# A change to a kernel

A Trainium2 kernel in raw Bass. Each change is traced through the code before it is run; then its result is given, and at the end why.

## The inputs

From the reference program:

~~~python
D_MODEL = 1024
BATCH = 1
SEQ = 512
DEPTH = 2
HEAD_DIM = 64
RET_HEADS = 8
DIL_HEADS = 8
SB_HEADS = D_MODEL // HEAD_DIM
RET_WIDTH = RET_HEADS * HEAD_DIM
DIL_WIDTH = DIL_HEADS * HEAD_DIM
SB_WIDTH = SB_HEADS * HEAD_DIM
HYB_IN = 4 * RET_WIDTH + 3 * DIL_WIDTH
D_FF = 2816
BLOCK = 128
RET_CHUNK = 128
RET_ROPE_THETA = 10000.0
ROPE_THETA = 500000.0
ROPE_DIM = HEAD_DIM // 4
DILATED_PATTERNS = ((128, 1), (512, 4), (2048, 16))
NORM_EPS = 1e-6
GN_EPS = 1e-5
N_EVEN = (DEPTH + 1) // 2
N_ODD = DEPTH // 2
MIX_WIDTH = D_MODEL
POOL_WIDTH = D_MODEL // 2
POOL_WINDOWS = (2, 4, 8, 16)
POOL_GROUPS = len(POOL_WINDOWS)
POOL_GC = POOL_WIDTH // POOL_GROUPS
NSA_HEADS = (MIX_WIDTH - POOL_WIDTH) // HEAD_DIM
KV_GROUPS = 2
HEADS_PER_GROUP = NSA_HEADS // KV_GROUPS
N_BRANCH = 3
CMP_LEN = 32
CMP_STRIDE = 16
SEL_LEN = 64
SEL_TOPN = 16
WINDOW = 512
Q_BLOCK = 128
D_FF_2 = 4 * D_MODEL
ROPE_THETA_2 = 10000.0
EPS = 1e-6
NEG = -1e30
FORCED_SCORE = 1e4
def setup_inputs(seed=0):
    out = dict(first_inputs(seed))
    for name, value in second_inputs(seed + 1).items():
        if name != "x":
            out[name + "_2"] = value
    return out
def setup_inputs(seed=0):
    import zlib
    import numpy as np
    out = dict(_drawn_inputs(seed))
    spreads = {}
    factors = {'ffn1_norm': 3.903,
     'ffn2_norm': 5.185,
     'ret_gn': 6.666,
     'final_norm': 2.67,
     'b_mod_2': 2.736,
     'norm1_2': 6.794,
     'q_norm_2': 8.0,
     'k_norm_2': 8.0}
    for name, (base, spread) in spreads.items():
        noise = np.random.default_rng([zlib.crc32(name.encode()), seed]).standard_normal(out[name].shape)
        drawn = base * np.exp(spread * noise) if base else spread * noise
        out[name] = __import__('jax').numpy.asarray(drawn.astype(out[name].dtype))
    for name, factor in factors.items():
        out[name] = (out[name] * factor).astype(out[name].dtype)
    return out
~~~

## The kernel

This version passes the check below. Parts that the changes do not touch are left out, as marked.

~~~python
from contextlib import ExitStack
import numpy as np
import concourse.bass as bass
from concourse import mybir
P = 128
SEQ = 512
D = 1024
KC = D // P
TB = SEQ // P
HD = 64
DEPTH = 2
D_FF = 2816
# ... lines 13 to 28 left out
PARAM_COLS = {}
# ... lines 30 to 41 left out
NORMS = ["ffn1_0", "mix_0", "ffn2_0", "ffn1_1", "mix_1", "ffn2_1", "final", "n1_0", "n2_0", "n1_1", "n2_1"]
N_PARAM = layout(PARAM_COLS, [
# ... lines 44 to 58 left out
        self.hnorms = 0
        self.order = range(KC)
        self.fresh = False
        self.pending_split = None
# ... lines 63 to 65 left out
        self.deferred = False
# ... lines 67 to 80 left out
        self.mid = None
        self.soon = None
        self.third = None
# ... lines 84 to 90 left out
        self.rewrite = False
# ... lines 92 to 112 left out
def hybrid_stack_kernel(nc, A, out, stop=None):
# ... lines 114 to 176 left out
        for half in range(2):
# ... lines 178 to 187 left out
    with ExitStack() as ctx:
# ... lines 189 to 198 left out
        xT = sb("xT", [P, KC, SEQ])
# ... lines 200 to 218 left out
        params = sb("params", [P, N_PARAM])
# ... lines 220 to 250 left out
        def C(name, lo=0, n=None):
            at, width = CONST_COLS[name]
            return consts[:, at + lo:at + (width if n is None else lo + n)]
        def PR(name, i, n=1):
            at, _ = PARAM_COLS[name]
            return params[:, at + i:at + i + n]
        s = {}
        for name in [
            "in_loaded", "first_loaded", "first_hi", "first_lo", "zeroed", "consts_loaded", "bank_done", "bcast_done", "gate_normed", "norm_chain", "x_final", "x_factor", "w_hi_done",
            "w_lo_done", "slab_used", "evac_act", "evac_dve", "a_hi_done", "a_lo_done", "up_normed", "x_ready",
            "sq_done", "sq_added", "sums_done", "sums_copied", "ssq_done", "rms_done", "rstd_done", "h_full", "u_used", "w_lo_half", "gm_joined", "scaled", "pool_loaded", "h_hi_done", "h_lo_done", "rope_cos",
            "rope_rot", "rope_moved", "rope_sin", "rope_done", "hn_sq", "hn_sum", "hn_ms", "hn_rms", "hn_chain", "hn_bcast",
            "hn_done", "dv_half", "dv_first", "ff_scaled", "bias_col", "dec_loaded", "ret_s", "ret_p", "ret_o", "ret_copy", "ret_mean", "ret_cen", "ret_gate",
            "ret_y", "att_s", "att_max", "att_exp", "att_t", "att_pt", "att_o", "att_rec", "att_r", "att_rc", "att_w",
            "att_y", "sb_z", "sb_abs", "sb_e", "sb_ln", "sb_sp", "sb_msk", "sb_high", "sb_low", "sb_sum",
            "sb_cut", "sb_a", "sb_exp", "sb_o", "sb_y", "pl_sum", "pl_tail", "pl_x", "pl_mm", "gate_t",
# ... lines 267 to 269 left out
            "v_bd",
        ]:
# ... lines 272 to 278 stand in the diff
            if not isinstance(i, int) or i >= 2:
                sp.wait_ge(s["w_lo_done"], i - 1)
            for dst, src in fill(raw[:, e % 2]):
                sp.dma_start(dst, src).then_inc(w_loaded[e % 2], 16)
        def split_hi(eng, i, e):
            eng.wait_ge(w_loaded[e % 2], i * 16 + (32 - 16 * (e % 2)))
            if not isinstance(i, int) or i >= 2:
                eng.wait_ge(s["slab_used"], i - 1)
            eng.copy(w_hi[:, e % 2], raw[:, e % 2]).then_inc(s["w_hi_done"], 1)
        def split_lo(eng, i, e):
            eng.wait_ge(s["w_hi_done"], i + 1)
            eng.tensor_tensor(w_lo[:, e % 2], raw[:, e % 2], w_hi[:, e % 2].bitcast(F32),
                              ALU.subtract).then_inc(s["w_lo_done"], 1)
        def part_hi(eng, i, part, parts):
            if part == 0:
                eng.wait_ge(w_loaded[i % 2], i * 16 + (32 - 16 * (i % 2)))
                eng.wait_ge(s["slab_used"], i - 1)
            cols = slice(part * SLAB // parts, (part + 1) * SLAB // parts)
            ins = eng.copy(w_hi[:, i % 2, cols], raw[:, i % 2, cols])
            if part == parts - 1:
                ins.then_inc(s["w_hi_done"], 1)
        def part_lo(eng, i, part, parts):
            if part == 0:
                eng.wait_ge(s["w_hi_done"], i + 1)
            cols = slice(part * SLAB // parts, (part + 1) * SLAB // parts)
            ins = eng.tensor_tensor(w_lo[:, i % 2, cols], raw[:, i % 2, cols], w_hi[:, i % 2, cols].bitcast(F32), ALU.subtract)
            if part == parts - 1:
                ins.then_inc(s["w_lo_done"], 1)
            return ins
# ... lines 308 to 322 left out
        def proj_piece_T(pe, e, bank, piece, inc, soon=None, soon_at=2):
            wbuf, hbuf = (w_hi, w_lo), (h_hi, h_lo)
            for k in range(KC):
                for n, (a, b) in enumerate(THREE):
                    at = k * 256 + piece * P
                    mm = pe.matmul(ps[:, bank], wbuf[a][:, e % 2, at:at + P], hbuf[b][:, k],
                                   start=(k == 0 and n == 0), stop=(k == KC - 1 and n == 2))
                if k == soon_at and soon:
                    soon()
            if inc:
                mm.then_inc(s["slab_used"], 1)
        def keep_warm(pe, bank, n=1):
            for _ in range(n):
                pe.matmul(ps[:, bank], h_hi[:, 7, 0:P], h_hi[:, 7], start=True, stop=True)
        def pe_sums(pe, c, j):
            pe.wait_ge(s["sq_done"], c.sq + (4, 4, 6, 8)[j])
            for o in range(2):
                mm = pe.matmul(ps[qk_rows(o), 1], PR("ones", 0, HD), act[:, 2 * j + o], start=(j == 0), stop=(j == 3),
                               skip_group_check=True)
            if j == 3:
                mm.then_inc(s["sums_done"], 1)
                c.sq += KC
        def pe_added_means(pe, c):
            c.added += 1
            pe.wait_ge(s["sq_added"], 3 * c.added)
            for b in range(TB):
                mm = pe.matmul(ps[:, 0, b:b + 1], act[:, 0, b * P:(b + 1) * P], PR("col_d", 3, 1),
                               start=(b == 0), stop=(b == TB - 1), skip_group_check=True)
            mm.then_inc(s["ssq_done"], 1)
            c.sq += KC
        def pe_two_means(pe, c, i):
            pe.wait_ge(s["sq_done"], c.sq + i + 1)
# ... lines 355 to 360 left out
        def pe_fold(pe, c, col, n):
            c.folds += 1
            pe.wait_ge(s["sums_copied"], c.folds)
            for b in range(TB):
                mm = pe.matmul(ps[:, 0, n * b:n * b + n], rstd[:, b * P:(b + 1) * P], PR("col_d", col, n),
                               start=(b == 0), stop=(b == TB - 1), skip_group_check=True)
            mm.then_inc(s["ssq_done"], 1)
        def pe_bcast(pe, c, of=rcol, bank=1, chain=6):
            c.chain += chain
            if c.norm == 1:
                pe.wait_ge(s["consts_loaded"], 16)
            pe.wait_ge(s["norm_chain"], c.chain)
            for b in range(TB):
                mm = pe.transpose(ps[:, bank, b * P:(b + 1) * P], of[:, b:b + 1].to_broadcast([P, P]), C("ident"))
            mm.then_inc(s["bcast_done"], 1)
        def pe_first_proj(pe, c):
            first = c.norm == 1
            if first:
                pe.wait_ge(s["first_lo"], 1)
            else:
                pe.wait_ge(s["w_lo_done"], c.slab + 1)
# ... lines 382 to 388 stand in the diff
                        mm = pe.matmul(ps[:, bank + piece], wbuf[a][:, c.slab % 2, at:at + P], hbuf[b][:, k],
                                       start=(i == 0 and n == 0), stop=(i == KC - 1 and n == 2))
                if i == KC - 1:
                    mm.then_inc(s["slab_used"], 1)
                elif not c.deferred and not c.rewrite:
                    mm.then_inc(s["u_used"], 1)
            for i, k in enumerate(c.order):
                if first and i == KC // 2:
                    pe.wait_ge(s["w_lo_done"], 1)
                chunk(i, k)
                if c.deferred:
                    pass
                elif c.kinds == 2:
# ... lines 402 to 404 left out
                    elif i == 5:
                        pe_bcast(pe, c, r_both, 1, 7)
                elif i == 1:
                    for j in range(4):
                        pe_sums(pe, c, j)
                elif i == 2:
# ... lines 411 to 426 stand in the diff
            c.slab += 1
            c.proj += 1
            if c.deferred:
                return 1
            c.hnorms += 1
            c.rewrite = True
# ... lines 433 to 435 left out
            for i, k in enumerate(c.order):
                chunk(i, k)
                if i == 2 and c.kinds == 2:
                    pe_bcast(pe, c, rcol, 3, 6)
            c.rewrite = False
# ... lines 441 to 445 left out
        def pe_proj(pe, c, n, kind):
# ... lines 447 to 457 left out
            s0, q0 = c.slab, c.proj
            def first_by_piece():
                bank = 4 + 2 * (q0 % 2)
                pe.wait_ge(s["w_lo_half"], c.rewrites)
                pe.wait_ge(s["scaled"], 2 * c.rewrites - 1)
                proj_piece_T(pe, s0, bank, 0, False, lambda: pe.wait_ge(s["w_lo_done"], s0 + 1), 3)
                pe.wait_ge(s["scaled"], 2 * c.rewrites)
                proj_piece_T(pe, s0, bank + 1, 1, True)
            def step(j, e):
                if c.by_piece:
                    c.by_piece = False
                    first_by_piece()
                    return
                pe.wait_ge(s["w_lo_done"], j + (s0 + 1))
                if not isinstance(j, int) or q0 + j >= 2:
                    pe.wait_ge(s["evac_act"], j + (q0 - 1))
                    pe.wait_ge(s["evac_dve"], j + (q0 - 1))
                bank = 4 + 2 * ((q0 + e) % 2)
                if kind == "G":
                    wbuf, hbuf = (w_hi, w_lo), (h_hi, h_lo)
                    for k in range(KC):
                        for m, (a, b) in enumerate(THREE):
                            mm = pe.matmul(ps[0:24, bank], wbuf[a][:, (s0 + e) % 2, k * 256:k * 256 + 24], hbuf[b][:, k],
                                           start=(k == 0 and m == 0), stop=(k == KC - 1 and m == 2))
                    mm.then_inc(s["slab_used"], 1)
                    return
                if kind == "T":
                    soon, c.soon = c.soon, None
                    proj_piece_T(pe, s0 + e, bank, 0, False, soon)
# ... lines 487 to 493 stand in the diff
                for t in range(TB):
                    o = ps[:, bank + t // 2, (t % 2) * 256:(t % 2) * 256 + width]
                    for k in range(KC):
                        for m, (a, b) in enumerate(THREE):
                            mm = pe.matmul(o, hbuf[b][:, k, t * P:(t + 1) * P],
                                           wbuf[a][:, (s0 + e) % 2, k * 256:k * 256 + width],
                                           start=(k == 0 and m == 0), stop=(k == KC - 1 and m == 2))
                    if t == 0 and c.mid:
                        c.mid()
                        c.mid = None
                    elif t == 1 and c.soon:
                        c.soon()
                        c.soon = None
                    elif t == 2 and c.third:
                        c.third()
                        c.third = None
                mm.then_inc(s["slab_used"], 1)
            lo = 0
            if q0 < 2:
                for j in range(2 - q0):
                    step(j, j)
                lo = 2 - q0
            elif (c.soon or begins_early) and n > 1:
                step(0, 0)
                lo = 1
# ... lines 519 to 523 left out
        def dense_T(pe, c, n):
            for _ in range(n):
# ... lines 526 to 528 left out
                bank = 4 + 2 * (c.proj % 2)
# ... lines 530 to 541 left out
        def pe_next_half(pe, c):
            wbuf, hbuf = (w_hi, w_lo), (h_hi, h_lo)
            for j, kind in enumerate("TTVVTT"):
                pe.wait_ge(s["w_lo_done"], c.slab + 1)
                e = c.slab % 2
                for part in range(2):
                    p = 2 * j + part
                    bank = 6 + p % 2
# ... lines 550 to 556 left out
                    for t in (0,) if kind == "T" else (2 * part, 2 * part + 1):
                        for k in range(KC):
                            for m, (a, b) in enumerate(THREE):
                                first, final = k == 0 and m == 0, k == KC - 1 and m == 2
# ... lines 561 to 568 left out
                                if ticks == 48:
                                    mm.then_inc(s["slab_used" if part else "nh_mm"], 1)
# ... lines 571 to 573 left out
        def advance(fill, n):
            for _ in range(n):
                next(fill, None)
# ... lines 577 to 633 left out
        def half_unit(spec, d):
            lo, per = spec["fill"]
# ... lines 636 to 644 left out
        def pe_outp_stick(pe, c, products):
# ... lines 646 to 658 left out
            for d in c.order:
                mm = products(0, 1, d, False, True)
                mm.then_inc(s["slab_used" if d == c.order[-1] else "bank_done"], 1)
# ... lines 662 to 664 left out
        def pe_outp(pe, c, n, after="act"):
            s0, r0 = c.slab, c.outp
# ... lines 667 to 674 left out
            def begin(j):
                pe.wait_ge(s["w_lo_done"], j + (s0 + 1))
# ... lines 677 to 705 left out
            def step(j, e):
                begin(j)
                for half in range(2):
                    for d in range(KC):
                        mm = products(e, half, d, False, False)
                mm.then_inc(s["slab_used"], 1)
            first_then_pairs(pe, 1, n - 1, step)
            begin(n - 1)
            for d in update_order(c):
                products(n - 1, 0, d, False, False)
                mm = products(n - 1, 1, d, False, True)
                mm.then_inc(s["slab_used" if d == update_order(c)[-1] else "bank_done"], 1)
# ... lines 718 to 722 left out
        def beside_proj(eng, c, n, last, step_work, split, a_split=None):
            s0, q0 = c.slab, c.proj
            def step(j, e, more, after=False):
                now = (lambda: split(eng, j + (s0 + 2), s0 + e)) if more else None
                step_work(j, e, 4 + 2 * ((q0 + e) % 2), None if after else now)
                if after and more:
                    now()
# ... lines 730 to 736 stand in the diff
                step(n - 1, n - 1, not last, True)
            c.slab += n
# ... lines 739 to 744 left out
        def a_split_hi(eng, c, j, e, ahead=0):
# ... lines 746 to 758 left out
        def a_split_lo(eng, c, j, e, ahead=0):
# ... lines 760 to 765 left out
        def beside_outp(eng, c, n, last, split, a_split, begun):
            s0 = c.slab
# ... lines 768 to 777 left out
            s0, s1 = c.slab, c.slab + n
            def step(j, e, more, ahead):
                eng.wait_ge(s["slab_used"], j + (s0 + 1))
                if ahead:
                    a_split(eng, c, j + 2, e)
                if more:
                    split(eng, j + (s0 + 2), s0 + e)
# ... lines 785 to 814 left out
        def dve_turn(eng, c, xs, cos, sin, tmp, moved=m_two):
# ... lines 816 to 853 left out
        def dve_hn_factor(eng, c, m, w, col, upto=None, eps=EPS):
            c.hnb += 1
            ms, y, u = (hn_s[0:m, a, 0:w] for a in range(3))
            eng.wait_ge(s["hn_sum"], c.hnb if upto is None else upto)
# ... lines 858 to 906 left out
        def pe_attention(pe, c, spec, beside=None, begun=False, ahead=None):
            n = 4 * len(spec["pairs"])
            lo, per = spec["fill"]
# ... lines 910 to 954 left out
        def act_exp(eng, c, spec, i, heads=range(2)):
# ... lines 956 to 964 left out
        def act_attention(eng, c, spec, hook, begun=False):
            n = 4 * len(spec["pairs"])
            parts = spec["parts"]
            for i in range(-1, n + 1):
# ... lines 969 to 989 left out
                part = i - half_unit(spec, 3)
# ... lines 991 to 1008 left out
        def dve_attention(eng, c, spec, hook, gain, begun=False):
            n = 4 * len(spec["pairs"])
            n_mm = c.oq // 4 * 3
            for i in range(n + 2):
# ... lines 1013 to 1046 left out
                part = i - half_unit(spec, 3) - spec["parts"] - 1
# ... lines 1048 to 1067 left out
        def link(eng, ins, also=None):
            name = "dve_chain" if eng is nc.vector or "Vector" in type(eng).__name__ else "act_chain"
            if also is not None:
# ... lines 1071 to 1075 left out
        def _(sp):
# ... lines 1077 to 1079 left out
            def load_x(part):
                ks = slice(X_PARTS[part], X_PARTS[part + 1])
                sp.dma_start(xT[:, ks], A["xT"][:, ks]).then_inc(x_loaded[part], 16)
            w0, off0 = phases[1][2][0][1:]
            for half, landed in enumerate((s["first_loaded"], w_loaded[0])):
                ks = slice(4 * half, 4 * half + 4)
                for a in range(2):
                    sp.dma_start(raw[:, 0].rearrange("p (k n) -> p k n", n=256)[:, ks, a * P:(a + 1) * P],
# ... lines 1088 to 1102 stand in the diff
            decays_asked = False
            for pi, ph in enumerate(phases):
                if ph[0] == "proj":
# ... lines 1106 to 1129 left out
                elif ph[0] in ("nsa", "dilated") or ph[:2] == ("stick", 1):
# ... lines 1131 to 1137 left out
                    if ph[0] == "nsa":
                        sp.wait_ge(s["x_final"], KC)
                        sp.wait_ge(s["scaled"], 2 * (ph[1] + 1))
                        sp.dma_start(pool_w, A["pool_w_2"][ph[1]].rearrange("g c d -> c g d")).then_inc(s["pool_loaded"], 16)
                        sp.wait_ge(s["rope_moved"], 64 * (8 + 3 * (ph[1] + 1)))
# ... lines 1143 to 1158 left out
                elif ph[0] == "rope" and not decays_asked:
                    decays_asked = True
                    sp.wait_ge(s["x_ready"], KC * sum(q[0] == "outp" for q in phases[:pi]))
                    sp.dma_start(scr[:, 0:8], A["decays"].rearrange("h p t -> p h t")).then_inc(s["dec_loaded"], 16)
                elif ph[0] == "nsa_pre" and ph[2] == 1:
                    l = ph[1]
                    before = phases[:pi]
                    sp.wait_ge(s["x_ready"], KC * sum(q[0] == "outp" for q in before))
                    for g in range(2):
                        rows_g = slice(g * HD, g * HD + HD)
                        sp.dma_start(scr[rows_g, 4:12].rearrange("p a t -> p (a t)").rearrange("p (b l o) -> p b l o", b=2, l=CMP_LEN),
                                     A["cmp_w1_2"][l].rearrange("b (l d) o -> d b l o", d=HD)).then_inc(s["cm_w"], 16)
                        sp.dma_start(w2[rows_g], A["cmp_w2_2"][l].rearrange("b d o -> d b o")).then_inc(s["cm_w"], 16)
            outs = sum(ph[0] == "outp" for ph in phases)
            for i, d in enumerate(last_order):
                sp.wait_ge(s["x_ready"], KC * (outs - 1) + i + 1)
                sp.dma_start(out[:, d], xT[:, d]).then_inc(s["stored"], 16)
            sp.wait_ge(s["stored"], 16 * KC)
# ... lines 1177 to 1206 left out
        def slab_rope(c, j):
            bank = 4 + 2 * ((c.proj - 1) % 2)
# ... lines 1209 to 1254 left out
        def nh_ended(step):
            first = 0 if step == 0 else nh_ticks(step - 1, True)
# ... lines 1257 to 1280 left out
        def beside_projection(eng, c, ph, last, split, mine, name, next_ph=None, only=None):
            for i in range(len(ph[2])) if only is None else [only]:
                eng.wait_ge(s["slab_used"], c.slab + 1)
                bank = 4 + 2 * (c.proj % 2)
# ... lines 1285 to 1293 left out
                if ph[0] == "projG":
                    if mine == 0:
                        eng.copy(gates_T, ps[0:24, bank]).then_inc(s[name], 1)
# ... lines 1297 to 1310 left out
                elif c.first_scaled:
                    l = c.rewrites - 1
                    eng.wait_ge(s["bias_col"], 16)
                    for piece in range(2):
                        dst, _ = evac_projection(ph, i, bank, piece)
# ... lines 1316 to 1341 left out
                if c.factor and mine == 0:
                    eng.wait_ge(s["bcast_done"], c.bcasts)
                    eng.copy(rstd[:, :], ps[:, 3]).then_inc(s["x_factor"], 1)
# ... lines 1345 to 1354 left out
            eng.wait_ge(s["evac_dve"], c.proj)
        @block.tensor
# ... lines 1357 to 1365 stand in the diff
                    c.hnorms += 1
                    c.deferred = is_deferred(ph)
                    c.fresh = True
                    c.kinds = 1 if ph[3] is None else 2
# ... lines 1370 to 1413 left out
                elif ph[0] == "group_norm":
# ... lines 1415 to 1425 left out
                    elif step == 2:
                        def mid():
# ... lines 1428 to 1431 left out
                        def soon():
                            pe_hn_sum(pe, c, [nbuf[:, 0], nbuf[:, 1]], 0)
                        def third():
# ... lines 1435 to 1459 left out
                elif ph[0] == "stick":
                    half = ph[1]
                    u0 = 16 * half
                    q_at, k_at, v_of, _ = sb_homes(half)
                    if half == 0:
                        pe.wait_ge(s["evac_act"], c.proj - 2)
                        pe.wait_ge(s["evac_dve"], c.proj - 2)
                        next_half = pe_next_half(pe, c)
# ... lines 1468 to 1510 left out
                    def sb_o(v):
                        u = u0 + v
                        pair, J = sb_unit(u)
                        pe.wait_ge(s["sb_cut"], 2 * (u + 1))
# ... lines 1515 to 1526 left out
                    for v in range(17):
                        if half and v == 0:
                            advance(next_half, 24)
                        if v + ahead < 16:
                            sb_z(v + ahead)
                        if v < 16:
                            if half == 0:
# ... lines 1534 to 1541 stand in the diff
                                advance(out_half, 6)
                            sb_a(v)
# ... lines 1544 to 1550 stand in the diff
                                advance(out_half, 6)
                        if v:
                            sb_o(v - 1)
# ... lines 1554 to 1596 left out
                elif ph[0] == "nsa_pre":
# ... lines 1598 to 1608 left out
                    if step == 1:
                        pe.wait_ge(s["x_factor"], 1)
# ... lines 1611 to 1661 left out
        def _(eng):
# ... lines 1663 to 1665 left out
            eng.wait_ge(s["first_loaded"], 32)
            eng.copy(w_hi[:, 0, half], raw[:, 0, half]).then_inc(s["first_hi"], 1)
            eng.wait_ge(s["in_loaded"], 16)
            c.pending_split = lambda: split_hi(eng, 1, 1)
            for pi, ph in enumerate(phases):
                last = pi == last_slabs
                if ph[0] == "norm":
                    n = c.norm
                    c.deferred = is_deferred(ph)
                    c.mod = ph[2] if c.deferred else None
                    if ph[3] is not None:
# ... lines 1677 to 1679 left out
                    for i, k in enumerate(c.order):
                        if c.outs:
                            eng.wait_ge(s["x_ready"], KC * (c.outs - 1) + i + 1)
                        elif i in X_PARTS:
                            if i == X_PARTS[2]:
                                eng.wait_ge(w_loaded[0], 32)
# ... lines 1686 to 1696 stand in the diff
                    if ph[3] is not None:
                        eng.wait_ge(s["norm_chain"], c.chain + 2)
                        eng.activation(small[:, 52:56], small[:, 48:52], ACT.Sqrt).then_inc(s["rms_done"], 1)
                        c.chain += 7
                    eng.wait_ge(s["norm_chain"], c.chain + 1)
                    eng.activation(small[:, 52:56], small[:, 48:52], ACT.Sqrt).then_inc(s["rms_done"], 1)
                    c.chain += 6
                    eng.wait_ge(s["bcast_done"], c.bcasts + 1)
                    eng.copy(rstd[:, :], ps[:, 1]).then_inc(s["rstd_done"], 1)
                    c.rstds += 1
                    if not c.deferred:
                        c.hnorms += 1
# ... lines 1709 to 1726 left out
                elif ph[0] == "proj":
                    def work(j, e, bank, split):
# ... lines 1729 to 1733 left out
                        if ph[1] == "swiglu":
                            eng.wait_ge(s["gate_normed"], j + (c.proj - c.relus + 1))
# ... lines 1736 to 1745 left out
                            split()
                    n = len(ph[2])
                    c0 = ph[2][0][2] // P
# ... lines 1749 to 1754 stand in the diff
                    if ph[1] == "swiglu":
                        c.swiglus += n
                    else:
                        c.ffs += n
                elif ph[0] == "outp":
                    if pi + 1 < len(phases) and phases[pi + 1][0] in ("norm", "mods"):
                        eng.preload_act_table_set("sqrt_and_others")
                    beside_outp(eng, c, ph[3], last, split_hi, last_y_hi if ph[5] == "stick" else a_split_hi, ph[5])
# ... lines 1763 to 1765 left out
                    if c.pending_split and phases[pi + 1:] and phases[pi + 1][0] == "proj":
                        c.pending_split()
                        c.pending_split = None
# ... lines 1769 to 1777 left out
                elif ph[0] == "group_norm":
# ... lines 1779 to 1783 left out
                    if step in (0, 1):
                        if step == 1:
                            eng.wait_ge(s["hn_sum"], 1)
                        for i in range(2):
                            g = 2 * step + i
                            eng.wait_ge(s["ret_cen"], g + 1)
                            eng.activation(nbuf[:, i], act[:, g], ACT.Square).then_inc(s["hn_sq"], 1)
# ... lines 1791 to 1821 left out
                elif ph[0] == "stick":
                    half = ph[1]
                    u0, s0 = 16 * half, c.slab
# ... lines 1825 to 1828 left out
                    def sb_logs(v):
# ... lines 1830 to 1834 left out
                        if half and J == 3 and v == 4:
                            eng.wait_ge(s["slab_used"], s0)
# ... lines 1837 to 1865 left out
                    for v in range(16):
# ... lines 1867 to 1870 left out
                        if half == 0:
                            for p in nh_ended(v):
                                if 4 <= p < 8:
                                    if p == 4:
                                        eng.wait_ge(s["mod_row"], 16 * DEPTH * 6)
                                    if p % 2:
                                        eng.wait_ge(s["slab_used"], s0 + p // 2 + 1)
# ... lines 1878 to 1882 left out
                                                      ps[:, 6 + p % 2, b * 256:(b + 1) * 256], rcol[:, t:t + 1])
                                    ins.then_inc(s["nh_v"], 1)
# ... lines 1885 to 1894 stand in the diff
                                split_hi(eng, s0 + 2, s0)
                            if v == 9:
# ... lines 1897 to 1899 left out
                            if v == 12:
                                split_hi(eng, s0 + 3, s0 + 1)
# ... lines 1902 to 1908 left out
                elif ph[0] == "nsa":
# ... lines 1910 to 1924 left out
                    for j in range(2):
                        eng.wait_ge(s["cb_mix"], 4 * l + 2 * order.index(1) + j + 1)
# ... lines 1927 to 1939 left out
                elif ph[0] == "nsa_pre":
                    l, step = ph[1:]
                    def squares(chunk):
                        eng.wait_ge(s["evac_act"], c.proj)
                        eng.wait_ge(s["evac_dve"], c.proj)
                        for i in range(2):
                            eng.activation(nbuf[:, i], act[:, chunk + i], ACT.Square).then_inc(s["hn_sq"], 1)
# ... lines 1947 to 1963 left out
                    elif step == 3:
# ... lines 1965 to 1968 left out
                        eng.activation(k_cmp[:, 1, 0:N_CMP], ps[:, 2, 64:64 + N_CMP], ACT.Square).then_inc(s["hn_sq"], 1)
# ... lines 1970 to 1975 left out
                            eng.copy(k_cmp[(1 - g) * HD:(2 - g) * HD, 1, 0:N_CMP],
                                     k_cmp[g * HD:(g + 1) * HD, 0, 0:N_CMP]).then_inc(s["kd_copy"], 1)
# ... lines 1978 to 1984 stand in the diff
                    dst = m_in[:, k % 2, 0:width]
                    if rows_of > 1:
# ... lines 1987 to 2025 left out
            for g in range(DEPTH * 6):
                l, part = g // 6, g % 6
# ... lines 2028 to 2072 left out
            eng.wait_ge(s["consts_loaded"], 16)
# ... lines 2074 to 2117 left out
        def _(eng):
            c = Cursor()
            eng.memset(nbuf[:, 0], 0.0).then_inc(s["zeroed"], 1)
            half = slice(0, SLAB // 2)
            eng.wait_ge(s["first_hi"], 1)
            eng.tensor_tensor(w_lo[:, 0, half], raw[:, 0, half], w_hi[:, 0, half].bitcast(F32), ALU.subtract
                              ).then_inc(s["first_lo"], 1)
            eng.wait_ge(s["in_loaded"], 16)
# ... lines 2126 to 2133 left out
            for pi, ph in enumerate(phases):
                last = pi == last_slabs
                if ph[0] == "norm":
# ... lines 2137 to 2149 left out
                    def low(i, k):
                        eng.wait_ge(s["h_hi_done"], KC * c.hnorms + i + 1)
                        eng.scalar_tensor_tensor(h_lo[:, k], xT[:, k], norm_gain(ph, k), h_hi[:, k].bitcast(F32),
                                                 ALU.mult, ALU.subtract).then_inc(s["h_lo_done"], 1)
                    for i, k in enumerate(c.order):
# ... lines 2155 to 2158 left out
                        if n == 0 and i == X_PARTS[2] + 1:
                            eng.wait_ge(s["w_hi_done"], 1)
                            rest = slice(SLAB // 2, SLAB)
                            eng.tensor_tensor(w_lo[:, 0, rest], raw[:, 0, rest], w_hi[:, 0, rest].bitcast(F32),
# ... lines 2163 to 2169 stand in the diff
                            eng.tensor_tensor(act[:, 0:half], act[:, 0:half], act[:, half:2 * half], ALU.add
                                              ).then_inc(s["sq_added"], 1)
# ... lines 2172 to 2177 stand in the diff
                    ms, y, u, ss = (small[:, 48 + 4 * a:52 + 4 * a] for a in range(4))
                    def factor(to):
                        c.roots += 1
                        eng.wait_ge(s["rms_done"], c.roots)
                        link(eng, eng.reciprocal(y, y), "norm_chain")
                        link(eng, eng.tensor_tensor(u, ms, y, ALU.mult), "norm_chain")
                        link(eng, eng.tensor_tensor(u, u, y, ALU.mult), "norm_chain")
                        link(eng, eng.tensor_scalar(u, u, -0.5, 1.5, ALU.mult, ALU.add), "norm_chain")
                        link(eng, eng.tensor_tensor(to, y, u, ALU.mult), "norm_chain")
                    eng.wait_ge(s["ssq_done"], n + 1)
                    if ph[3] is None:
                        link(eng, eng.tensor_scalar(ms, ps[:, 0, 0:TB], EPS, None, ALU.add), "norm_chain")
# ... lines 2190 to 2195 stand in the diff
                        link(eng, eng.tensor_scalar(ss, means[:, 0], EPS, EPS, ALU.add, ALU.mult), "norm_chain")
                        link(eng, eng.tensor_tensor(ms, ss, means[:, 1], ALU.add), "norm_chain")
                        factor(r_both)
                        link(eng, eng.tensor_scalar(ms, means[:, 0], EPS, None, ALU.add), "norm_chain")
                        factor(rcol[:, :])
                        c.bcasts += 1
                    if not c.deferred:
                        c.hnorms += 1
                        m = c.hnorms
                        l, part = ph[2]
# ... lines 2206 to 2208 left out
                        def full(i):
                            k = c.order[i]
                            if i >= 2:
                                eng.wait_ge(s["h_lo_done"], KC * m + i - 1)
                            eng.scalar_tensor_tensor(nbuf[:, i % 2], xT[:, k], gmod[:, l, part // 3, k:k + 1], rstd[:, :],
                                                     ALU.mult, ALU.mult).then_inc(s["h_full"], 1)
                        def low(i):
# ... lines 2216 to 2218 left out
                            eng.scalar_tensor_tensor(h_lo[:, k], nbuf[:, i % 2], mods[:, at:at + 1],
                                                     h_hi[:, k].bitcast(F32), ALU.add, ALU.subtract
                                                     ).then_inc(s["h_lo_done"], 1)
# ... lines 2222 to 2226 left out
                        if ph[3] is not None:
                            def final(half, gain=ph[3] * KC):
                                eng.wait_ge(s["x_factor"], 1)
                                for k in range(4 * half, 4 * half + 4):
                                    eng.scalar_tensor_tensor(xT[:, k], xT[:, k], PR("norms", gain + k), rstd[:, :],
                                                             ALU.mult, ALU.mult).then_inc(s["x_final"], 1)
# ... lines 2233 to 2235 left out
                elif ph[0] == "proj":
                    def work(j, e, bank, split):
# ... lines 2238 to 2240 left out
                        if ph[1] == "swiglu":
                            eng.wait_ge(s["slab_used"], j + (c.slab + 1))
                            eng.tensor_tensor(st[:, 0:SEQ], ps[:, bank], rstd[:, :], ALU.mult).then_inc(s["gate_normed"], 1)
                            eng.tensor_tensor(st[:, SEQ:], ps[:, bank + 1], rstd[:, :], ALU.mult).then_inc(s["up_normed"], 1)
# ... lines 2245 to 2250 left out
                        else:
                            eng.wait_ge(s["slab_used"], j + (c.slab + 1))
                            eng.tensor_tensor(st[:, 0:SEQ], ps[:, bank], rstd[:, :], ALU.mult)
                            eng.tensor_tensor(st[:, SEQ:], ps[:, bank + 1], rstd[:, :], ALU.mult).then_inc(s["ff_scaled"], 1)
# ... lines 2255 to 2269 left out
                elif ph[0] == "outp":
# ... lines 2271 to 2276 left out
                    def update(i, ph=ph, order=c.order, base=base, slabs=c.slab):
# ... lines 2278 to 2283 left out
                        if i < KC - 1:
                            eng.wait_ge(s["bank_done"], base + i + 1)
# ... lines 2286 to 2380 left out
                elif ph[0] == "stick":
                    half = ph[1]
                    u0, s0 = 16 * half, c.slab
                    q_at, k_at, _, y_at = sb_homes(1)
# ... lines 2385 to 2411 left out
                    def sb_cut(v):
                        u = u0 + v
                        for o in range(2):
                            eng.wait_ge(s["sb_exp"], 2 * u + o + 1)
                            w = sb_w(u, o, P)
                            eng.tensor_tensor(w, w, C("strict"), ALU.min).then_inc(s["sb_cut"], 1)
# ... lines 2418 to 2430 left out
                    def next_half_T(p):
                        if p % 2:
                            eng.wait_ge(s["slab_used"], (s0 - 6 if half else s0) + p // 2 + 1)
                        else:
                            eng.wait_ge(s["nh_mm"], p // 2 + 1)
                        at = q_at + p if p < 4 else k_at + p - 8
                        eng.scalar_tensor_tensor(act[:, at], ps[:, 6 + p % 2], HD ** -0.5 if p < 4 else 1.0, rstd[:, :],
                                                 ALU.mult, ALU.mult).then_inc(s["nh_t"], 1)
                    def out_part(d):
                        if d % 4 == 3:
                            eng.wait_ge(s["slab_used"], s0 + d // 4 + 1)
                        else:
                            eng.wait_ge(s["oq_mm"], c.oq // 4 * 3 + d // 4 * 3 + d % 4 + 1)
                        eng.scalar_tensor_tensor(xT[:, d], ps[:, 7], 1.0, xT[:, d], ALU.mult, ALU.add
                                                 ).then_inc(s["oq_x"], 1)
                    def out_more(d):
                        if d == KC - 1:
                            eng.wait_ge(s["slab_used"], s0 + 3)
                        else:
                            eng.wait_ge(s["om_mm"], d + 1)
                        eng.scalar_tensor_tensor(xT[:, d], ps[:, 7], 1.0, xT[:, d], ALU.mult, ALU.add
                                                 ).then_inc(s["om_x"], 1)
                    for v in range(ahead):
                        sb_softplus(v)
# ... lines 2455 to 2471 stand in the diff
                        if v % 4 == 0 and v:
                            sb_y((u0 + v) // 4 - 1)
                        if v < 16 and half == 0:
                            for p in nh_ended(v):
                                if p < 4 or p >= 8:
                                    next_half_T(p)
# ... lines 2478 to 2485 stand in the diff
                                    eng.wait_ge(s["sb_y"], 4)
                                    eng.tensor_tensor(h_lo[:, 4 + g], act[:, g], h_hi[:, 4 + g].bitcast(F32), ALU.subtract
                                                      ).then_inc(s["oq_lo"], 1)
                            if v == 7:
                                split_lo(eng, s0 + 2, s0)
# ... lines 2491 to 2495 left out
                            if v == 13:
                                split_lo(eng, s0 + 3, s0 + 1)
# ... lines 2498 to 2506 left out
                elif ph[0] == "nsa":
# ... lines 2508 to 2538 left out
                    for j in range(2):
                        eng.wait_ge(s["cb_mix"], 4 * l + 2 * mix_order(c).index(0) + j + 1)
# ... lines 2541 to 2568 left out
                    eng.wait_ge(s["x_final"], KC)
# ... lines 2570 to 2712 left out
def kernel(**inputs):
# ... lines 2714 to 2717 left out
    A = {n: nc.dram_tensor(f"in_{n}", a.shape, mybir.dt.from_np(a.dtype), kind="ExternalInput").ap()
# ... lines 2719 to 2723 left out
~~~

## The check

Each version is built for the chip and then run in the instruction-level simulator with its race detector on. The run must end, and the outputs must be finite and agree with the reference within bounds. A version can fail by a data race, a semaphore race, a deadlock, NaN or inf, wrong values, a read of memory that it has not written, or a refusal by the build. The simulator fills memory that was never written with NaN and refuses most reads of bytes that still belong to an earlier tile. The race detector takes semaphore waits and drains, with what follows from them, as order. Queue order serves between TensorE's matmuls and transposes, except in the row-tile case below; on another engine it does not order a compute instruction's write after an earlier compute instruction's read, whatever the distance. It also counts as data races, when nothing orders them, two engines on one PSUM bank and 32-partition quadrant, reads included; two matmuls from different row tiles of one tiling mode into one bank and quadrant; and two Pool instructions in which different Q7 cores both read or both write the same 16 partitions, the cores being counted from each operand's start partition. A wait on an engine's compute instruction covers its earlier compute instructions. Most reads of SBUF or PSUM bytes last written under another tensor's name are refused, padding included.

## Change 1, to the kernel above

~~~diff
--- before.py
+++ after.py
@@ -272,7 +272,8 @@
             s[name] = sem(name)
         w_loaded = [sem("w_loaded_even"), sem("w_loaded_odd")]
         x_loaded = [sem("x_loaded_0"), sem("x_loaded_1"), sem("x_loaded_2"), sem("x_loaded_3")]
-        X_PARTS = (0, 1, 3, 5, KC)
+        X_PARTS = (0, 1, 2, 4, KC)
+        N_GAINS = len(NORMS) * KC
         sem_mod_even, sem_mod_odd = sem("mod_loaded_even"), sem("mod_loaded_odd")
         block = ctx.enter_context(nc.Block())
         def load_slab(sp, i, e, fill):
@@ -382,7 +383,7 @@
             def chunk(i, k):
                 bank = 4 + 2 * (c.proj % 2)
                 wbuf, hbuf = (w_hi, w_lo), (h_hi, h_lo)
-                pe.wait_ge(s["h_lo_done"], KC * (c.hnorms - 1) + (i if c.rewrite else max(i, 1)) + 1)
+                pe.wait_ge(s["h_lo_done"], KC * (c.hnorms - 1) + (i if c.rewrite or first else max(i, 1)) + 1)
                 for piece in range(2):
                     at = k * 256 + piece * P
                     for n, (a, b) in enumerate(THREE):
@@ -411,16 +412,14 @@
                     pe_fold(pe, c, 0, 1)
                 elif i == 4:
                     pe_bcast(pe, c)
-                if first and i == 4:
-                    for j in range(3):
-                        pe_sums(pe, c, j)
-                elif first and i == 7:
-                    pe_sums(pe, c, 3)
-                elif c.deferred and not first and i == 7:
+                if c.deferred and not first and i == 7:
                     pe_added_means(pe, c)
             if first:
-                c.soon = lambda: pe_fold(pe, c, 0, 1)
-                c.mid = lambda: pe_bcast(pe, c)
+                def means():
+                    pe.wait_ge(s["in_loaded"], 32)
+                    pe_added_means(pe, c)
+                c.mid = means
+                c.third = lambda: pe_bcast(pe, c)
             elif c.deferred:
                 c.soon = lambda: pe_bcast(pe, c)
             c.fresh = False
@@ -487,7 +486,8 @@
                     if c.mid:
                         c.mid()
                         c.mid = None
-                    proj_piece_T(pe, s0 + e, bank + 1, 1, True)
+                    third, c.third = c.third, None
+                    proj_piece_T(pe, s0 + e, bank + 1, 1, True, third, 3)
                     return
                 width = 256
                 wbuf, hbuf = (w_hi, w_lo), (h_hi, h_lo)
@@ -730,7 +730,7 @@
             if a_split is None:
                 run_steps(eng, c, n, last, step)
             else:
-                step(0, 0, True)
+                step(0, 0, s0 > 0)
                 first_then_pairs(eng, 1, n - 1, lambda j, e: step(j, e, True))
                 a_split(eng, c, 0, 0, n)
                 a_split(eng, c, 1, 1, n)
@@ -1088,15 +1088,16 @@
                                  rows(w0)[:, ks, a * off0:a * off0 + P]).then_inc(landed, 16)
                 load_x(2 * half)
                 if half == 0:
-                    sp.dma_start(params[:, :], A["params"]).then_inc(s["in_loaded"], 16)
+                    sp.dma_start(params[:, 0:N_GAINS], A["params"][:, 0:N_GAINS]).then_inc(s["in_loaded"], 16)
                 load_x(2 * half + 1)
+            sp.dma_start(params[:, N_GAINS:], A["params"][:, N_GAINS:]).then_inc(s["in_loaded"], 16)
             def load(n, fill):
                 s0 = c.slab
-                lo = min(max(0, 2 - s0), n)
+                lo = min(max(0, 3 - s0), n)
                 for j in range(lo):
                     if s0 + j > 0:
                         load_slab(sp, s0 + j, s0 + j, lambda dst: fill(dst, j))
-                    if s0 + j == 1:
+                    if s0 + j == 2:
                         sp.dma_start(consts[:, :], A["consts"]).then_inc(s["consts_loaded"], 16)
                 first_then_pairs(sp, lo, n, lambda j, e: load_slab(sp, j + s0, s0 + e, lambda dst: fill(dst, j)))
                 c.slab += n
@@ -1357,9 +1358,8 @@
         def _(pe):
             c = Cursor()
             pe.wait_ge(s["zeroed"], 1)
-            for _ in range(7):
+            for _ in range(5):
                 pe.matmul(ps[:, 2], nbuf[:, 0, 0:P], nbuf[:, 0], start=True, stop=True)
-            pe.wait_ge(s["in_loaded"], 16)
             for ph in phases:
                 if ph[0] == "norm":
                     c.norm += 1
@@ -1534,8 +1534,8 @@
                                 if v == 0:
                                     wait_projections(pe, c)
                                 advance(next_half, 39 if v == 0 else 7)
-                            elif v == 1:
-                                advance(next_half, 12)
+                            elif v in (1, 2):
+                                advance(next_half, 12 - 3 * v)
                             elif v >= 12:
                                 advance(out_more, 6)
                             elif v >= 4:
@@ -1544,7 +1544,7 @@
                             if half == 0:
                                 advance(next_half, 6)
                             elif v == 0:
-                                advance(next_half, 12)
+                                advance(next_half, 9)
                             elif v >= 12:
                                 advance(out_more, 6)
                             elif v >= 4:
@@ -1686,11 +1686,14 @@
                                 eng.copy(w_hi[:, 0, SLAB // 2:], raw[:, 0, SLAB // 2:]).then_inc(s["w_hi_done"], 1)
                             eng.wait_ge(x_loaded[X_PARTS.index(i)], 16)
                         eng.mul(h_hi[:, k], xT[:, k], norm_gain(ph, k)).then_inc(s["h_hi_done"], 1)
-                        eng.activation(act[:, i], xT[:, k], ACT.Square).then_inc(s["sq_done"], 1)
+                        if n:
+                            eng.activation(act[:, i], xT[:, k], ACT.Square).then_inc(s["sq_done"], 1)
                     if c.pending_split:
                         c.pending_split()
                     c.pending_split = None
-                    if n == 0 or not c.deferred and ph[3] is None:
+                    if n == 0:
+                        split_hi(eng, 2, 2)
+                    if not c.deferred and ph[3] is None:
                         c.folds += 1
                         eng.wait_ge(s["sums_done"], c.folds)
                         eng.copy(rstd[:, :], ps[:, 1]).then_inc(s["sums_copied"], 1)
@@ -1749,6 +1752,7 @@
                     if c.mod:
                         eng.wait_ge(s["bias_col"], 16 * (3 + 4 * c.mod[0] + 2 * (c0 // FF2_HALF)))
                     if c.proj == 0:
+                        eng.wait_ge(s["in_loaded"], 32)
                         eng.activation(c_act[:, :], PR("c", 0, KC), ACT.Silu).then_inc(s["mod_silu"], 1)
                     c.relus = c.proj - c.swiglus
                     beside_proj(eng, c, n, last, work, split_hi, a_split_hi)
@@ -1885,10 +1889,11 @@
                                 if p % 2:
                                     split_hi(eng, s0 + p // 2 + 2, s0 + p // 2)
                         else:
-                            if v == 1:
+                            if v in (4, 5):
+                                for part in (2 * v - 8, 2 * v - 7):
+                                    part_hi(eng, s0 + 1, part, 4)
+                            if v in (2, 3):
                                 eng.wait_ge(s["slab_used"], s0)
-                                split_hi(eng, s0 + 1, s0 + 1)
-                            if v in (2, 3):
                                 for g in (2 * v - 4, 2 * v - 3):
                                     eng.copy(h_hi[:, 4 + g], act[:, g]).then_inc(s["oq_hi"], 1)
                             if v == 7:
@@ -1978,7 +1983,11 @@
         @block.gpsimd
         def _(eng):
             loaded = [sem_mod_even, sem_mod_odd]
-            eng.wait_ge(s["in_loaded"], 16)
+            for k in range(KC):
+                if k in X_PARTS:
+                    eng.wait_ge(x_loaded[X_PARTS.index(k)], 16)
+                eng.tensor_tensor(act[:, k], xT[:, k], xT[:, k], ALU.mult).then_inc(s["sq_done"], 1)
+            eng.wait_ge(s["in_loaded"], 32)
             eng.wait_ge(s["mod_silu"], 1)
             def accumulate(g, src, col, width=D, rows_of=1, quiet=None):
                 def load_rows(k):
@@ -2163,7 +2172,10 @@
                                               ALU.subtract).then_inc(s["w_lo_done"], 1)
                     low(KC - 1, c.order[KC - 1])
                     c.pending = None
-                    if c.deferred and n:
+                    if n == 0:
+                        c.pending_split()
+                        c.pending_split = None
+                    if c.deferred:
                         eng.wait_ge(s["sq_done"], c.sq + KC)
                         for half in (4, 2, 1):
                             c.added += 1
@@ -2172,6 +2184,8 @@
                             if half > 1:
                                 eng.wait_ge(s["sq_added"], c.added)
                     c.sq += KC
+                    if n == 0:
+                        split_lo(eng, 2, 2)
                     if c.pending_split:
                         c.pending_split()
                     c.pending_split = None
@@ -2190,6 +2204,7 @@
                         factor(rcol[:, :])
                         if n == 0:
                             eng.wait_ge(s["consts_loaded"], 16)
+                            eng.wait_ge(s["in_loaded"], 32)
                         c.bcasts += 1
                     else:
                         means = ps[:, 0, 0:2 * TB].rearrange("p (b a) -> p a b", a=2)
@@ -2455,17 +2470,18 @@
                     c.base = 12 * half
                     for v in range(17):
                         if half:
-                            if v < 2:
-                                next_half_T(10 + v)
+                            if v in (0, 3):
+                                next_half_T(10 + v // 3)
                             for d in om_ended(v, 0):
                                 out_more(d)
                         if v + ahead < 16:
                             sb_softplus(v + ahead)
                         if v < 16:
-                            sb_cut(v)
                             if half:
                                 for d in oq_ended(v, 1):
                                     out_part(d)
+                            sb_cut(v)
+                            if half:
                                 for d in om_ended(v, 1):
                                     out_more(d)
                             sb_low(v + 1)
@@ -2478,8 +2494,9 @@
                                 if p % 2:
                                     split_lo(eng, s0 + p // 2 + 2, s0 + p // 2)
                         elif v < 16:
-                            if v == 1:
-                                split_lo(eng, s0 + 1, s0 + 1)
+                            if v in (5, 6):
+                                for part in (2 * v - 10, 2 * v - 9):
+                                    part_lo(eng, s0 + 1, part, 4)
                             if v in (2, 3):
                                 for g in (2 * v - 4, 2 * v - 3):
                                     eng.wait_ge(s["oq_hi"], 4 * (c.oq // KC) + g + 1)
~~~

### Trace

1. The hunks in order:
   - X_PARTS becomes (0,1,2,4,8); N_GAINS = 11*8 = 88.
   - `chunk` waits h_lo_done per i on the first norm.
   - First norm on PE: pe_sums and pe_fold give way to pe_added_means (c.mid) and pe_bcast (c.third).
   - The T step runs `third` inside piece 1.
   - beside_proj's `step(0, 0, s0 > 0)`.
   - SP: params arrive in two DMAs, both on in_loaded; three slabs load up front; consts follow slab 2.
   - PE: 5 warm matmuls, and no in_loaded wait.
   - Stick on PE: next_half quotas.
   - Act: no squares at n == 0, and split_hi(2,2).
   - Act: in_loaded 32 before Silu.
   - Act stick: slab s0+1 split in quarters at v = 4, 5.
   - Pool: squares into act[:, k], then in_loaded 32.
   - DVE: pending split, adds at n == 0, split_lo(2,2), in_loaded 32.
   - DVE stick: next_half_T at v = 0, 3; out_part before sb_cut; part_lo at v = 5, 6.

2. X parts. load_x(0..3) brings chunks 0, 1, 2-3 and 4-7, each on its own x_loaded. Act waits `i in X_PARTS` at 0,1,2,4, and w_loaded[0] 32 at i = 2. DVE splits the rest of slab 0 at i = 3, after w_hi_done 1. PE needs w_lo_done 1 at i = 4. No cycle: DVE's wait depends on Act's i = 2 only.

3. `chunk` for the first norm: h_lo_done >= i+1 instead of max(i,1)+1, with c.hnorms = 1. DVE produces h_lo in order, so i = 0 waits for 1. This is the exact chunk read, and the wait closes it.

4. First-norm squares. Does anything else count sq_done at n = 0? Act's Square is under `if n:`, and Pool adds 8. DVE waits sq_done >= 0+8, then adds with halves 4, 2, 1, with c.added reaching 3. PE's c.added = 1 waits sq_added 3, then reads act[:, 0] and `PR("col_d", 3, 1)` of params. PE's c.sq rises by 8 in pe_added_means, DVE's by 8 at its tail. Folds: PE no longer folds for the first norm; Act's copy is now only under `not c.deferred and ph[3] is None`, so both counts drop by one if the first norm is deferred, which the old `n == 0 or` implies. The counts agree.

5. Pool operands: act and xT are SBUF, all from partition 0, and each core stays on its own 16 partitions. Pool's read of xT is ordered before later xT updates by sq_done through DVE. Act's later overwrites of act follow the factor chain. This closes.

6. Slabs 1 and 2. `lo = min(3, n)`; j = 1 loads raw[1], and j = 2 has i = 2, so it waits w_lo_done >= 1, when raw[0] is consumed. w_loaded[0] reaches 64, and split_hi(2,2) waits 2*16+32 = 64. Wait values 32 and 64 are separated, because slab 2 is issued only after w_lo_done 1, itself after Act's 32. split_hi(2,2) waits slab_used >= 1, the end of PE's first projection. Could this lock? PE's first projection needs only h_lo, first_lo and w_lo_done 1. DVE runs the pending split (w_hi_done 2), the adds, then split_lo(2,2) after w_hi_done 3; PE reaches slab_used 1 without them. Then PE's piece 0 needs w_lo_done 2, mid needs sq_added 3, third needs norm_chain 6. DVE needs ssq_done from mid and rms_done from Act, which follows split_hi(2,2). No cycle. `step(0,0,False)` skips slab 2's duplicate split; j = 1 splits slab 3, so each is split once.

7. Consts are issued after slab 2's wait on w_lo_done 1; pe_bcast waits consts_loaded 16 at c.norm == 1. Closed.

8. Params. SP issues `sp.dma_start(params[:, 0:N_GAINS], ...).then_inc(s["in_loaded"], 16)`, then load_x(1), the second half of slab 0, load_x(2), load_x(3), and then `params[:, N_GAINS:]` with the same `in_loaded`, 16. Is there an SP wait between the two? The printed loop has none among its shown lines; line 1088 onward runs straight through to the second DMA, and SP does not wait for a DMA to land.
   Consumers: Act `eng.wait_ge(s["in_loaded"], 16)` before its loop, and DVE the same; both remain. PE mid, Act Silu, Pool and DVE wait for 32.
   The total 32 is safe. Is 16 safe? The Trainium skill's DMA page says each DMA's 16 is made of increments by up to 16 engines finishing independently, that completion is not FIFO per issuing engine, and that with two DMAs in flight on one semaphore a wait for the first's count can be met by early increments of the second. So in_loaded = 16 may hold, say, 12 from the gains DMA and 4 from the rest, while gain columns on some partitions are still absent. Act then multiplies xT by `norm_gain(ph, k)`.

9. Does another wait order the second DMA after the 16-wait? Act's wait of 16 follows first_loaded 32 and the first copy, but SP waits for none of Act's semaphores before the second params DMA; the first such wait is w_lo_done 1 in load_slab(2), which comes after it. The old code had a single DMA on in_loaded, so 16 was its whole count. The x parts have one semaphore each. Thus the 16-waits can be met by different increments on every schedule.

10. Stick half 1. PE quotas: 24 + 9 (second call at v = 0) + 9 (v = 1) + 6 (v = 2) = 48, against 24+12+12 before. DVE takes piece 10 at v = 0 after nh_mm, and piece 11 at v = 3 after slab_used, issued by PE at v = 2. Act's slab s0+1 parts: part 0 waits w_loaded and slab_used >= s0, and the last part increments w_hi_done once; DVE's part_lo mirrors it. Four quarters at (4,5) and (5,6) cover parts 0..3. out_part now precedes sb_cut(v), but its PE products come before sb_o(v), the reader of that cut. out_half's own waits are left out; nothing printed there fails.

11. Weighing: the deadlock, counting and act-buffer questions close. The one open fault is the pair of unordered DMAs on in_loaded against the waits for 16 on Act and DVE, met at the start of the kernel. The data-race reading of the same fault follows from the semaphore one, so the forecast is a semaphore race on in_loaded.

Verdict before the run: it fails with a semaphore race (chance of passing: 20 in 100).

### Result

The version failed with a semaphore race.

~~~text
SemaphoreRace: Activation (I-10754) waits for semaphore $100 in_loaded >= 16, which can be met by SP (I-95) (incremented it to 16) and also by SP (I-101) (incremented it to 32): on hardware the wait may pass after either.
~~~

## Trying a fix

Steps 8 and 9 found it: Activation (I-10754) is Act's wait for `in_loaded` 16, SP (I-95) the gains DMA, SP (I-101) the DMA of `params[:, N_GAINS:]`. An SP wait between the two orders the second increment and also mends DVE's wait, without another semaphore.

~~~diff
--- before.py
+++ after.py
@@ -1091,4 +1091,5 @@
                     sp.dma_start(params[:, 0:N_GAINS], A["params"][:, 0:N_GAINS]).then_inc(s["in_loaded"], 16)
                 load_x(2 * half + 1)
+            sp.wait_ge(s["in_loaded"], 16)
             sp.dma_start(params[:, N_GAINS:], A["params"][:, N_GAINS:]).then_inc(s["in_loaded"], 16)
             def load(n, fill):
~~~

SP now issues the second `params` DMA only after the gains DMA has brought `in_loaded` to 16, so its increment follows those that Act and DVE count. Waits for 32 still see both. The gains DMA depends on no other engine, so no cycle arises. The slab loads behind the wait start later. The remaining risk is a second fault in the moved squares or the stick schedule, parts of which are left out. Chance of passing: 80 in 100.

The patched version passed the check.

The run confirms that the wait before the second `params` DMA clears the race and that no second fault shows in the simulator; the patched version was not run on a chip. It cures the fault with more order than needed: the two `params` DMAs can no longer be in flight together, and SP's later slab loads queue behind the wait. A semaphore of its own for the second DMA would keep that overlap.

## Why change 1 failed

The message says that Activation's wait for 16 can be met by either `params` DMA. The Trainium skill's DMA page gives the reason: up to 16 engines post a completion separately, and two DMAs in flight on one semaphore let a wait pass before the first has fully landed. A chip could be harmed too, since Activation's `eng.mul(..., norm_gain(ph, k))` could read gains that have not arrived; that corruption is not run. Before the change, a single DMA on `in_loaded` gave the protection.

The trace in hindsight. The trace's forecast was right, and steps 8 and 9 decided it. One detail is wrong: step 9 counts `w_lo_done` among Activation's semaphores, though DVE raises it; that wait still comes after the second `params` DMA, so the conclusion stands. Recounted, 32 + 32 = 64 for slab 2, 24 + 9 + 9 + 6 = 48 for the next_half quota, and 32 in total on `in_loaded` all hold. Step 10 rested partly on left-out lines (`out_half`'s own waits), and step 5 did not quote the later writers of `act`. The patched version keeps those parts unchanged and passes in the simulator, which tests them only as a whole, since no hunk was run alone. The message names Activation; DVE's equal wait for 16 is exposed by the same rule, since nothing orders the second increment after it either, and the patched version orders the second increment after the first for both.

To carry over. When one DMA is split into two on the same semaphore, check every wait for less than the new total: with both in flight, a count of 16 no longer identifies the first DMA.
